# A change to a kernel

A Trainium2 kernel in Tile. Each change is traced through the code before it is run; then its result is given, and at the end why.

## The inputs

From the reference program:

~~~python
D_MODEL = 1024
BATCH = 1
SEQ = 256
DEPTH = 2
GRID_W = 64
CTX_LEN = 256
N_MIXERS = 2
N_HEADS = 16
HEAD_DIM = D_MODEL // N_HEADS
NA_KH = 8
NA_KW = 16
SWA_KV_HEADS = 4
SWA_GROUP = N_HEADS // SWA_KV_HEADS
SWA_WINDOW = 128
SWA_BLOCK = 128
D_FF = 4 * D_MODEL
ROPE_BASE = 10000.0
NORM_EPS = 1e-6
NEG_INF = -1e30
N_NA_LAYERS = (DEPTH + 1) // 2
N_SWA_LAYERS = DEPTH // 2
DEPTH_2 = 1
ATTN_HEADS = 8
ATTN_QK_DIM = 32
ATTN_V_DIM = 2 * ATTN_QK_DIM
ATTN_WIDTH = ATTN_HEADS * ATTN_V_DIM
Q_BLOCK = 128
SSM_HEADS = 16
SSM_HEAD_DIM = 64
SSM_WIDTH = SSM_HEADS * SSM_HEAD_DIM
SSM_GROUPS = 2
SSM_HEADS_PER_GROUP = SSM_HEADS // SSM_GROUPS
SSM_STATE = 128
CONV_WIDTH = 4
CHUNK = 128
MIX_WIDTH = ATTN_WIDTH + SSM_WIDTH
D_FF_2 = 2816
EPS = 1e-6
Q_COLS = ATTN_HEADS * 2 * ATTN_QK_DIM
K_COLS = ATTN_HEADS * 2 * ATTN_QK_DIM
V_COLS = ATTN_WIDTH
Z_COLS = SSM_WIDTH
XBC_COLS = SSM_WIDTH + 2 * SSM_GROUPS * SSM_STATE
DT_COLS = SSM_HEADS
_drawn_inputs = setup_inputs
def setup_inputs(seed=0):
    out = dict(first_inputs(seed))
    for name, value in second_inputs(seed + 1).items():
        if name != "x":
            out[name + "_2"] = value
    return out
def setup_inputs(seed=0):
    import zlib
    import numpy as np
    out = dict(_drawn_inputs(seed))
    spreads = {}
    factors = {'g_mix': 8.0,
     'g_mlp': 3.343,
     'na_q_gain': 8.0,
     'na_k_gain': 8.0,
     'na_rpb': 8.0,
     'swa_q_gain': 8.0,
     'swa_k_gain': 8.0,
     'swa_sink': 8.0,
     'lambda_q1_2': 8.0,
     'lambda_k1_2': 200.0,
     'lambda_q2_2': 3.113,
     'lambda_k2_2': 200.0,
     'attn_subln_g_2': 26.432,
     'conv_b_2': 30.272,
     'ffn2_pre_g_2': 8.783,
     'ffn2_post_g_2': 17.737,
     'ffn1_pre_g_2': 8.0,
     'ffn1_post_g_2': 8.0,
     'mix_pre_g_2': 6.567,
     'dt_bias_2': 4.598,
     'a_log_2': 5.909,
     'd_skip_2': 8.0,
     'ssm_norm_g_2': 24.672,
     'mix_post_g_2': 8.0}
    for name, (base, spread) in spreads.items():
        noise = np.random.default_rng([zlib.crc32(name.encode()), seed]).standard_normal(out[name].shape)
        drawn = base * np.exp(spread * noise) if base else spread * noise
        out[name] = __import__('jax').numpy.asarray(drawn.astype(out[name].dtype))
    for name, factor in factors.items():
        out[name] = (out[name] * factor).astype(out[name].dtype)
    return out
~~~

## The kernel

This version passes the check below. Parts that the changes do not touch are left out, as marked.

~~~python
from contextlib import ExitStack
import numpy as np
import concourse.bass as bass
import concourse.tile as tile
from concourse import mybir
from concourse.masks import make_identity
F32 = mybir.dt.float32
F32R = mybir.dt.float32r
AF = mybir.ActivationFunctionType
ALU = mybir.AluOpType
AX = mybir.AxisListType.X
PSUM = bass.MemoryType.PSUM
DRAM = bass.MemoryType.DRAM
P = 128
D = 1024
KD = D // P
# ... lines 17 to 20 left out
def run(gen):
    for _ in gen:
# ... lines 23 to 42 left out
class Kernel:
    def __init__(self, ctx, tc, I, out, phases):
        self.tc = tc
        self.nc = tc.nc
        self.I = I
        self.out = out
        pool = lambda name, bufs=1, **kw: ctx.enter_context(tc.tile_pool(name=name, bufs=bufs, **kw))
# ... lines 50 to 52 left out
        self.rawp = pool("rawp", 4)
        self.hip = pool("hip", 3)
# ... lines 55 to 57 left out
        self.gap = pool("gap", 2)
# ... lines 59 to 62 left out
        self.to = pool("to", 4)
        self.sm = pool("sm", 6)
        self.sq = pool("sq", 1)
# ... lines 66 to 74 left out
        self.lo_cycle = "v"
        self.phases = phases
        self.uh = self.up.tile([P, KD, 512], F32R, name="uh")
        self.ul = self.up.tile([P, KD, 512], F32R, name="ul")
# ... lines 79 to 82 left out
        if "l0" in phases:
            self.lo_cycle = LC[0]
            self.layer0()
        if "l1" in phases:
            self.lo_cycle = LC[1]
            self.layer1()
        self.lo_cycle = "v"
        if "f1" in phases:
            self.ffn("ffn1")
        if "mix" in phases:
            self.lo_cycle = LC[2]
            self.mix()
            self.lo_cycle = "v"
# ... lines 96 to 99 left out
    def tl(self, pool, shape, dtype, tag):
        self.n += 1
        return pool.tile(shape, dtype, tag=tag, name=f"{tag}_{self.n}")
# ... lines 103 to 131 left out
    def home(self, kind):
        if kind == "b":
            return self.big(), self.big()
        a, b, m, n = (self.op, self.op, "oh", "ol") if kind == "o" else (self.hip, self.lop, "hi", "lo")
        return self.tl(a, [P, 1024], F32R, m), self.tl(b, [P, 1024], F32R, n)
    def split(self, raw, a, b, kind="h"):
        nc = self.nc
        hi, lo = (d.rearrange("p (a b) -> p a b", a=a) for d in self.home(kind))
        self.hi_copy(hi, raw)
        self.nlo = getattr(self, "nlo", -1) + 1
        pool = self.lo_cycle[self.nlo % len(self.lo_cycle)] == "p"
        self.tt(pool, lo, raw, hi.bitcast(F32), ALU.subtract)
        return hi, lo
    def hi_copy(self, hi, raw):
        if self.queue:
            behind = self.queue.pop(0)
            if behind:
                with self.tc.issue_after(behind.ins):
# ... lines 150 to 163 left out
    def setup(self, phases):
        nc, I = self.nc, self.I
# ... lines 166 to 172 left out
        self.ctx = self.xp.tile([P, 2, D], F32, name="ctx")
        if "l1" in phases and "l0" not in phases:
            for t in range(2):
                nc.sync.dma_start(self.ctx[:, t, :], I["ctx"][0, t * P : (t + 1) * P, :])
        self.ident = c([P, P], "ident")
        make_identity(nc, self.ident)
        self.identr = c([P, P], "identr", F32R)
        nc.vector.tensor_copy(self.identr, self.ident)
        self.mhalf = c([P, 32], "mhalf")
        nc.gpsimd.memset(self.mhalf, -0.5)
        csil = self.tmp2()[:16, :P]
        nc.scalar.activation(csil, crow, AF.Silu)
        pt = self.pa()
        nc.tensor.transpose(pt[:, :16], csil, self.ident[:16, :16])
        self.cvec = c([P, KD, 32], "cvec")
        nc.gpsimd.memset(self.cvec, 0.0)
        nc.vector.tensor_copy(self.cvec[:, :, 0:2], pt[:, :16].rearrange("p (v k) -> p k v", v=2))
        rows = self.tmp2()[:, :P]
        nc.gpsimd.memset(rows, 0.0)
        r = 0
# ... lines 193 to 205 stand in the diff
        self.cols = c([P, P], "cols")
        nc.vector.tensor_copy(self.cols, pt[:, :P])
        self.modc = [c([P, 48, 2], f"modc{l}") for l in range(2)]
    def col(self, name, n=8, off=0):
        r = self.col_at[name] + off
        return self.cols[:, r : r + n]
    def bcast(self, ap1d, n, name=None):
        t = self.cst.tile([P, n], F32, name=name) if name else self.tmp2()[:, :n]
        self.nc.sync.dma_start(t, ap1d.broadcast_to([P, n]))
        return t
    def ada(self, l, r, groups=(0, 1, 2, 3)):
        nc, I = self.nc, self.I
        ng = len(groups)
        at = lambda g: slice(r * 2048 + g * 512, r * 2048 + g * 512 + 512)
# ... lines 220 to 226 stand in the diff
            for h in range(0, ng, 2):
                w = self.raw(2, 512)
# ... lines 229 to 238 stand in the diff
                    ps[32 * j : 32 * j + 32, :],
                    self.cvec[:, k, :],
                    raws[j // 2][:, j % 2, :],
                    start=k == 0,
                    stop=k == KD - 1,
# ... lines 244 to 249 stand in the diff
        if r > 0:
            dr = self.tl(self.drp, [4, 2, 512], F32, "dr")
            for g in ((0, 1) if r == 1 else (2, 3)):
                nc.sync.dma_start(dr[g], row[32 * g : 32 * g + 2, :])
            self.garow[(l, r)] = dr
        pt = self.pa()
        pv = pt.rearrange("p (b g w) -> p g b w", b=4, g=4)
        for b in range(4):
            nc.tensor.transpose(pt[:, b * P : b * P + n], row[:n, b * P : (b + 1) * P], self.ident[:n, :n])
        mv = self.modc[l][:, r * 16 : r * 16 + 16, :].rearrange("p (g b) v -> p g b v", g=4)
        if ng == 4:
            nc.vector.tensor_copy(mv, pv[:, :, :, 0:2])
        else:
            for j, g in enumerate(groups):
                nc.vector.tensor_copy(mv[:, g], pv[:, j, :, 0:2])
        yield
    def gate(self, l, r, v):
        t = self.tl(self.gap, [P, D], F32, "ga")
        dr = self.garow[(l, r)]
        g0 = 0 if r == 1 else 2
        for h in range(2):
            self.nc.sync.dma_start(t[:, h * 512 : h * 512 + 512], dr[g0 + h, v : v + 1, :].broadcast_to([P, 512]))
        return t
    def modscale(self, l, which, k0=0, k1=KD):
        ft = (8 if which == "mix" else 32) + k0
        n = k1 - k0
        t = self.small(2 * n).rearrange("p (k v) -> p k v", v=2)
        g = self.col("g_mix" if which == "mix" else "g_mlp", n, 8 * l + k0)
        self.nc.vector.scalar_tensor_tensor(
# ... lines 279 to 281 left out
            g.unsqueeze(2).broadcast_to([P, n, 2]),
# ... lines 283 to 291 left out
    def norm_rows(self, st):
        nc = self.nc
        xt = (self.x, self.ctx)[st]
# ... lines 295 to 309 left out
    def norm_cols(self, st, xn, scale, bias, k2s=range(KD // 2)):
        nc = self.nc
        uh, ul = self.uh, self.ul
        for k2 in k2s:
            pt = self.pa()
            for kk in range(2):
                for t in range(2):
                    k = 2 * k2 + kk
                    nc.tensor.transpose(
                        pt[:, (kk * 2 + t) * P : (kk * 2 + t + 1) * P], xn[t][:, k * P : (k + 1) * P], self.ident
                    )
            t32 = self.tmp2()
            for kk in range(2):
                k = 2 * k2 + kk
                cs = slice(kk * 256, kk * 256 + 256)
                last = nc.scalar.activation(t32[:, cs], pt[:, cs], AF.Identity, scale=scale(k), bias=bias(k))
            t3 = t32.rearrange("p (k n) -> p k n", k=2)
            hv = uh[:, 2 * k2 : 2 * k2 + 2, st * 256 : st * 256 + 256]
            lv = ul[:, 2 * k2 : 2 * k2 + 2, st * 256 : st * 256 + 256]
            nc.vector.tensor_copy(hv, t3)
            self.tt(k2 % 2, lv, t3, hv.bitcast(F32), ALU.subtract)
        return last
# ... lines 332 to 341 left out
    def row_norm(self, name):
        g = self.tl(self.gap, [P, D], F32, "ga")
        self.nc.sync.dma_start(g, self.I[name][0:1, :].broadcast_to([P, D]))
        return g
    def norm_tile(self, t, g):
# ... lines 347 to 355 left out
        nc.vector.tensor_reduce(tot, q, AX, ALU.add)
        r = self.rstd(tot, 1, False)
        xn = self.tmp4()
        for h in range(2):
            cs = slice(h * 512, h * 512 + 512)
            nc.vector.scalar_tensor_tensor(xn[:, cs], self.x[:, t, cs], r, g[:, cs], ALU.mult, ALU.mult)
            pt = self.pa()
            for b in range(4):
                k = 4 * h + b
                nc.tensor.transpose(pt[:, b * P : (b + 1) * P], xn[:, k * P : (k + 1) * P], self.ident)
            pv = pt.rearrange("p (k n) -> p k n", k=4)
            hv = self.uh[:, 4 * h : 4 * h + 4, t * P : (t + 1) * P]
            last = nc.scalar.copy(hv, pv)
            nc.vector.tensor_tensor(
                self.ul[:, 4 * h : 4 * h + 4, t * P : (t + 1) * P], pv, hv.bitcast(F32), ALU.subtract
            )
        return last
    def mm3(self, ps, sh, sl, mh, ml, first, last):
# ... lines 374 to 380 stand in the diff
        if fresh:
            banks = [(bank or self.pg)() for _ in range(ntp)]
            if ps is not None:
                ps.extend(banks)
        else:
            banks = ps
        ks = list(ks)
        for j in range(0, len(ks), 4):
            kk = ks[j : j + 4]
            n = len(kk)
            w = self.raw(4, 256)
            for src, c0 in pieces:
                nc.sync.dma_start(
                    w[:, :n, c0 : c0 + src.shape[1]],
                    src[kk[0] * P : (kk[0] + n) * P, :].rearrange("(k p) f -> p k f", p=P),
                )
            hi, lo = self.split(w[:, :n], 4, 256) if n == 4 else self.split_part(w, 4, 256, n)
            if bank:
                yield
            for tp in range(ntp):
                for i in range(2):
                    o = banks[tp][:, i * 256 : i * 256 + 256]
                    for m, k in enumerate(kk):
                        sh, sl = lhs(k, 2 * tp + i)
                        first = fresh and j == 0 and m == 0 and i == 0
                        last = close and j + m == len(ks) - 1
                        mm = nc.tensor.matmul
                        mm(o, sh, hi[:, m, :], start=first, stop=False, skip_group_check=True)
                        mm(o, sh, lo[:, m, :], start=False, stop=False, skip_group_check=True)
                        mm(o, sl, hi[:, m, :], start=False, stop=last, skip_group_check=True)
                yield
        if close:
            for tp in range(ntp):
                emit(tp, banks[tp])
                yield
    def gemm_wide(self, src, nk, lhs, banks, emit):
        nc = self.nc
        ps = [bank() for bank in banks]
        for k0 in range(0, nk, 2):
            hi, lo = self.wide_piece(src, k0)
            for t in range(len(ps)):
                for m in range(2):
                    sh, sl = lhs(k0 + m, t)
                    self.mm3(ps[t], sh, sl, hi[:, m, :], lo[:, m, :], k0 + m == 0, k0 + m == nk - 1)
                if k0 == nk - 2:
                    emit(t, ps[t])
                yield
    def wide_piece(self, src, k0, kind="h"):
        w = self.raw(2, 512)
        self.nc.sync.dma_start(w, src[k0 * P : (k0 + 2) * P, :].rearrange("(k p) f -> p k f", p=P))
        return self.split(w, 2, 512, kind)
    def gemm_tail(self, src, nk, lhs, banks, emit, kinds, per=1):
        hold = len(kinds)
        ps = [bank() for bank in banks]
        held = []
# ... lines 436 to 442 stand in the diff
                continue
            hi, lo = self.wide_piece(src, k0)
# ... lines 445 to 455 stand in the diff
    def gemm_short(self, src, nk, lhs, ntok, emit):
        nc = self.nc
        w = self.raw(2, 512)
        nc.sync.dma_start(w[:, :nk], src.rearrange("(k p) f -> p k f", p=P))
        hi, lo = self.split(w, 2, 512)
        for t in range(ntok):
            ps = self.pg()
            for k in range(nk):
                sh, sl = lhs(k, t)
                self.mm3(ps, sh, sl, hi[:, k, :], lo[:, k, :], k == 0, k == nk - 1)
            emit(t, ps)
            yield
    def gemm_tok(self, src, lhs, ntok, emit, lead=1):
        nc = self.nc
        ps = [self.pg() for _ in range(ntok)]
        held = []
        for k0 in range(0, KD, 2):
            w = self.raw(2, 512)
            nc.sync.dma_start(w, src[k0 * P : (k0 + 2) * P, :].rearrange("(k p) f -> p k f", p=P))
            held.append((k0, *self.split(w, 2, 512)))
            if len(held) < lead:
# ... lines 477 to 488 stand in the diff
            yield
    def split_part(self, raw, a, b, kn):
        nc = self.nc
        hi = self.tl(self.hip, [P, 1024], F32R, "hi").rearrange("p (a b) -> p a b", a=a)
        lo = self.tl(self.lop, [P, 1024], F32R, "lo").rearrange("p (a b) -> p a b", a=a)
        self.hi_copy(hi[:, :kn], raw[:, :kn])
        nc.vector.tensor_tensor(lo[:, :kn], raw[:, :kn], hi[:, :kn].bitcast(F32), ALU.subtract)
        return hi, lo
    def gemm_feat_tile(self, src, rhs, ntok, pool=None):
        nc = self.nc
        w = self.raw(KD, P)
        nc.sync.dma_start(w, src.rearrange("(k p) f -> p k f", p=P))
        hi, lo = self.split(w, KD, P)
        uh, ul = rhs
        ps = (pool or self.pg)()
        for k in range(KD):
            self.mm3_feat(ps[:, :ntok], hi[:, k, :], lo[:, k, :], uh[:, k, :ntok], ul[:, k, :ntok], k)
        return ps
    def mm3_feat(self, ps, hi, lo, a, b, k):
        nc = self.nc
        nc.tensor.matmul(ps, hi, a, start=k == 0, stop=False)
        nc.tensor.matmul(ps, hi, b, start=False, stop=False)
        nc.tensor.matmul(ps, lo, a, start=False, stop=k == KD - 1)
    def gemm_feat_lead(self, srcs):
        nc = self.nc
        tiles = []
        for src in srcs:
            w = self.raw(KD, P)
            nc.sync.dma_start(w, src.rearrange("(k p) f -> p k f", p=P))
            tiles.append((*self.split(w, KD, P), self.pas()))
        for st in range(2):
            cs = slice(st * 256, st * 256 + 256)
            for hi, lo, ps in tiles:
                for k in range(KD):
                    a, b = self.uh[:, k, cs], self.ul[:, k, cs]
                    mm = nc.tensor.matmul
                    mm(ps[:, cs], hi[:, k, :], a, start=k == 0 and st == 0, stop=False, skip_group_check=True)
                    mm(ps[:, cs], lo[:, k, :], a, start=False, stop=False, skip_group_check=True)
                    mm(ps[:, cs], hi[:, k, :], b, start=False, stop=k == KD - 1, skip_group_check=True)
        return [ps for _, _, ps in tiles]
    def lead_tok(self, srcs, kinds):
        nc = self.nc
        pieces = []
        for src in srcs:
            for j in (0, 4):
                w = self.raw(4, 256)
                nc.sync.dma_start(w, src[j * P : (j + 4) * P, :].rearrange("(k p) f -> p k f", p=P))
                pieces.append(self.split(w, 4, 256, kinds[len(pieces)]))
        n = 256 * len(srcs)
# ... lines 538 to 552 stand in the diff
                if t == 0:
                    outs.append(self.pas())
                for j in range(2):
                    c0 = i * 256 + j * P
                    nc.tensor.transpose(
                        outs[i][:, j * 256 + t * P : j * 256 + (t + 1) * P], tok[:, c0 : c0 + P], self.ident
                    )
        return [[o[:, j * 256 : j * 256 + 256] for o in outs] for j in range(2)]
    def residual(self, gate, last=False, fast=False):
        nc = self.nc
        n = len(gate)
        sq = [self.squares(i, 2) for i in range(n)] if last else None
        def emit_at(c):
            def emit(t, ps):
                st = t // 2
                cs = slice(c * 512, c * 512 + 512)
                xv = (self.x, self.ctx)[st][:, t % 2, cs]
                y = self.tmp2()
                nc.vector.tensor_tensor(y, ps, gate[st][:, cs], ALU.mult)
                self.tt(not (last and (fast or t % 2)), xv, xv, y, ALU.add)
                if last:
# ... lines 574 to 576 left out
    def stack_pair(self, dst_h, dst_l, src, dup):
        nc = self.nc
        H = src.shape[1]
        if dup:
            s2 = src.unsqueeze(2).broadcast_to([P, H, 2, 64])
# ... lines 582 to 586 left out
    def transpose_out(self, src, dsts, t, eng):
# ... lines 588 to 592 left out
        for i, d in enumerate(dsts):
# ... lines 594 to 596 left out
    def headnorm(self, ps, H, n32, extra=None):
        nc = self.nc
        w = H * 64
        sq = self.tmp2()
# ... lines 601 to 604 left out
        nc.vector.tensor_tensor(
            n32.rearrange("p (h d) -> p h d", h=H),
            ps.rearrange("p (h d) -> p h d", h=H),
            r.unsqueeze(2).broadcast_to([P, H, 64]),
# ... lines 609 to 615 left out
    def softmax_T(self, ps, n, pth, ptl, qt, nkt, bias=None, sink=None):
# ... lines 617 to 656 left out
        ps = self.pa()
# ... lines 658 to 664 left out
    def attend(self, q, kh, kl, vs, oh, ol, pair, lane, o32, key0, bias=None, sink=None, tok0=0):
# ... lines 666 to 670 left out
        else:
            pth, ptl = (self.tmp4(F32R).rearrange("p (k n) -> p k n", k=4) for _ in range(2))
        for qt in range(2):
            ps = self.pscore()
            qs = q[:, tok0 + qt * P : tok0 + (qt + 1) * P]
            nc.tensor.matmul(ps[:, :n], qs, kh[:, key0:], start=True, stop=False)
            nc.tensor.matmul(ps[:, :n], qs, kl[:, key0:], start=False, stop=True)
            self.softmax_T(ps, n, pth, ptl, qt, nkt, bias(qt) if bias else None, sink)
            yield
        self.pv(pth, ptl, vs, o32, lane)
        if lane == 1:
            hv = oh[:, pair, tok0 : tok0 + 256]
            nc.scalar.copy(hv, o32)
            nc.vector.tensor_tensor(ol[:, pair, tok0 : tok0 + 256], o32, hv.bitcast(F32), ALU.subtract)
        yield
    def otiles(self):
        oh = self.tl(self.op, [P, 1024], F32R, "oh").rearrange("p (a n) -> p a n", a=2)
        ol = self.tl(self.op, [P, 1024], F32R, "ol").rearrange("p (a n) -> p a n", a=2)
        return oh, ol
# ... lines 690 to 697 stand in the diff
        nc.vector.scalar_tensor_tensor(gqk, gq, 0.125, gk, ALU.mult, ALU.mult)
        Tb = self.phase_const()
        nc.gpsimd.memset(Tb, 0.0)
        M = self.cst.tile([P, 6, 64], F32, name="namask")
        nc.gpsimd.memset(M, 0.0)
        for half in range(2):
            hp = slice(half * 64, half * 64 + 64)
            nc.gpsimd.affine_select(
                M[hp, :, 16:64], M[hp, :, 16:64], [[0, 6], [-1, 48]], ALU.is_ge, NEG, base=7 - 16, channel_multiplier=1
            )
            nc.gpsimd.affine_select(
                M[hp, :, 0:48], M[hp, :, 0:48], [[0, 6], [1, 48]], ALU.is_ge, NEG, base=8, channel_multiplier=-1
            )
        self.Tb = [Tb[:, o : o + 384].rearrange("p (a b) -> p a b", b=64) for o in (0, 640)]
        mc = self.modc[0]
        uh, ul = self.uh, self.ul
        lhs = lambda k, t: (uh[:, k, t * P : (t + 1) * P], ul[:, k, t * P : (t + 1) * P])
        xn = [self.norm_rows(st) for st in range(2)]
# ... lines 716 to 727 left out
        def qk(p, ks=range(KD), held=None, close=True):
            st = {nm: self.big() for nm in ("q", "kh", "kl")} if close else None
            G[p] = st
            def emit(tp, ps):
# ... lines 732 to 737 left out
                nc.gpsimd.tensor_tensor(q3, q3, gqk.unsqueeze(1).broadcast_to([P, 4, 64]), ALU.mult)
                v4 = lambda x: x.rearrange("p (h a d) -> p h a d", h=4, a=2)
                qs, k1, k2 = self.tmp2(F32R), self.tmp2(F32R), self.tmp2(F32R)
                self.stack_pair(v4(qs), None, q3, False)
                self.stack_pair(v4(k1), v4(k2), raw[:, 256:].rearrange("p (h d) -> p h d", d=64), True)
                for i, (x, nm) in enumerate(((qs, "q"), (k1, "kh"), (k2, "kl"))):
# ... lines 744 to 750 left out
            yield from self.gemm_pack(
                [(w[:, c : c + 128], 0), (w[:, 1024 + c : 1152 + c], 128)], ks, lhs, 2, emit, held, close, None if held is None else self.pg
            )
        def vgemm(g, ks=range(KD), held=None, close=True):
# ... lines 755 to 765 left out
            bank = None if held is None else self.pscore
            yield from self.gemm_pack([(src, 0)], ks, lhs, 2, emit, held, close, bank)
        def table(h):
            T = self.Tb[h % 2]
# ... lines 770 to 780 left out
        def attn(p):
# ... lines 782 to 786 left out
            for lane in range(2):
# ... lines 788 to 792 left out
                T = tables[h]
                def bias(qt, T=T):
                    at = T.offset + (128 if qt == 0 else 0)
                    b = bass.AP(T.tensor, at, [list(T.ap[0]), [Tb.offset + 384 - at, 2], [1, 256]])
# ... lines 797 to 804 left out
        def wo(g):
# ... lines 806 to 809 left out
            lo = lambda k, t: (oh[:, k, t * P : (t + 1) * P], ol[:, k, t * P : (t + 1) * P])
            em = self.residual([gates[0], gates[1]], g == 3)
            gens = [
                self.gemm_short(
                    I["na_wo"][0][g * 256 : (g + 1) * 256, c * 512 : c * 512 + 512], 2, lo, 4, em(c)
# ... lines 815 to 818 left out
            for st in range(2):
                for gen in gens:
                    for _ in range(2):
# ... lines 822 to 851 left out
        self.mlp(0, self.uh, self.ul, 4)
    def mlp(self, l, uh, ul, ntt):
        self.lo_cycle = "v"
        nc, I = self.nc, self.I
# ... lines 856 to 859 left out
        NQ = 4
        FQ = DFF1 // P // NQ
        def up(q, H):
            first = [self.gemm_feat_lead([w1[:, f * P : f * P + P] for f in range(2)])] if q == 0 and ntt == 4 else None
            for f in range(FQ):
                c0 = (q * FQ + f) * P
                if first and f < 2:
                    ps = first[0][f]
                else:
                    ps = self.gemm_feat_tile(w1[:, c0 : c0 + P], (uh, ul), ntok, self.pas)
# ... lines 870 to 879 left out
        def down(q, H):
            lhs = lambda k, t: tuple(a[:, k % per, t * P : (t + 1) * P] for a in H[k // per])
            last = q == NQ - 1
            em = self.residual(gates, last, True)
            for c in range(2):
                src = w2[q * FQ * P : (q + 1) * FQ * P, c * 512 : c * 512 + 512]
                if ntt == 2:
                    banks = [self.pg] * 2
                else:
                    banks = (MB0, MB1)[c]
                    banks = [{"g": self.pg, "a": self.pa, "s": self.pscore}[b] for b in banks]
                if not (c and last):
                    yield from self.gemm_wide(src, FQ, lhs, banks, em(c))
                elif ntt == 2:
                    nxt = "ffn1_pre_g_2" if "f1" in self.phases else None
                    yield from self.gemm_tail(src, FQ, lhs, banks, self.closing(em(c), nxt), T1)
                else:
# ... lines 897 to 902 left out
                    yield from self.gemm_tail(src, FQ, lhs, banks, emit, T0, 2)
        for q in range(NQ):
            H = []
            run(up(q, H))
            run(down(q, H))
    def layer1(self):
        nc, I = self.nc, self.I
# ... lines 910 to 922 left out
        for i, nm in enumerate(("rope_cos", "rope_sin")):
# ... lines 924 to 926 left out
        for i, (nm, g) in enumerate((("q", gqs), ("k", gk))):
            A, B = r64(2 + 2 * i), r64(3 + 2 * i)
            nc.vector.tensor_tensor(A, rope["rope_cos"], g.unsqueeze(1).broadcast_to([P, 2, 64]), ALU.mult)
# ... lines 930 to 956 left out
        uh, ul = self.uh, self.ul
        lhs = lambda k, t: (uh[:, k, t * P : (t + 1) * P], ul[:, k, t * P : (t + 1) * P])
        w = I["swa_wqkv"][0]
        def ropeit(n32, nm):
# ... lines 961 to 964 left out
            for s in range(2):
                for a in range(2):
                    Bv = B.rearrange("p t (a s f) -> p t a s f", a=2, s=2)[:, :, a, s, :]
                    nc.gpsimd.tensor_tensor(
                        v5(t2)[:, :, :, a, s, :],
                        v5(n32)[:, :, :, a, 1 - s, :],
                        Bv.unsqueeze(2).broadcast_to([P, 2, 4, 16]),
                        ALU.mult,
                    )
            nc.vector.tensor_tensor(v(n32), v(n32), A.unsqueeze(2).broadcast_to([P, 2, 4, 64]), ALU.mult)
# ... lines 975 to 978 left out
        def emit_k(tp, ps):
# ... lines 980 to 984 left out
            else:
                r3 = raw.rearrange("p (h d) -> p h d", h=8)
                nc.vector.tensor_tensor(r3, r3, gk.unsqueeze(1).broadcast_to([P, 8, 64]), ALU.mult)
            for t in range(2):
                k1 = self.tmp2(F32R)
                k2 = self.tmp2(F32R)
                self.stack_pair(
                    k1.rearrange("p (h a d) -> p h a d", h=4, a=2),
# ... lines 993 to 996 left out
                self.transpose_out(k1, kh, 2 * tp + t, 0)
# ... lines 998 to 1005 left out
        def qgemm(c):
# ... lines 1007 to 1025 left out
            yield from self.gemm_pack([(w[:, c * 256 : c * 256 + 256], 0)], range(KD), lhs, 1, emit)
        O = {}
        def attn(g):
# ... lines 1029 to 1031 left out
            for pair in range(2):
                o32 = self.otile()
                for lane in range(2):
                    hh = 2 * pair + lane
                    q = Q[g].rearrange("p (h n) -> p h n", h=4)[:, hh]
                    sl = lambda a: a[g // 2].rearrange("p (h n) -> p h n", h=2)[:, g % 2]
                    v = vt[g // 2].rearrange("p (t h d) -> p t h d", t=4, h=2)
                    yield from self.attend(
                        q,
                        sl(kh),
                        sl(kl),
                        [v[:, t, g % 2] for t in range(4)],
                        oh,
                        ol,
                        2 * (g % 2) + pair,
                        lane,
                        o32,
                        0,
                        lambda qt: (M[qt], lambda ps: ps),
                        sink[:, 4 * g + hh : 4 * g + hh + 1],
                    )
        gates = []
        def wo(j):
            if not gates:
                gates.append(self.gate(1, 1, 0))
            oh, ol = O[j]
# ... lines 1058 to 1064 stand in the diff
        run(self.gemm_pack([(w[:, 1024:1280], 0)], range(KD), lhs, 2, emit_k))
        run(self.gemm_pack([(w[:, 1280:1536], 0)], range(KD), lhs, 2, emit_v))
        weave(attn(0), braid(chain(qgemm(1), qgemm(2)), self.ada(1, 1), 6, 9), 12, 15)
        weave(attn(1), qgemm(3), 12, 3)
        weave(attn(2), wo(0), 12, 8)
        weave(attn(3), self.ada(1, 2), 12, 9)
        run(wo(1))
        self.mod_norms(1, "mlp")[0]()
        self.mlp(1, self.uh, self.ul, 2)
    def post_norm(self, name, factor, last=False):
        nc = self.nc
        g = self.tl(self.gap, [P, D], F32, "ga")
        nc.sync.dma_start(g, self.I[name][0:1, :].broadcast_to([P, D]))
        ssq = self.small(6).rearrange("p (t c) -> p t c", t=2)
        nc.gpsimd.memset(ssq[:, :, 2], EPS)
        ys = [self.tmp4(), self.tmp4()]
        def block(c, t, ps):
            cs = slice(c * 512, c * 512 + 512)
# ... lines 1083 to 1085 left out
        sqs = None if last else self.squares(0, 2)
        def emit_last(t, ps):
# ... lines 1088 to 1091 left out
            for h in range(2):
# ... lines 1093 to 1095 left out
                if last:
# ... lines 1097 to 1110 left out
    def enter(self, name):
# ... lines 1112 to 1116 left out
        return self.uh, self.ul
    def ffn(self, pre):
        nc, I = self.nc, self.I
        wg, wu, wd = (I[f"{pre}_{n}_2"][0] for n in ("w_gate", "w_up", "w_down"))
        uh, ul = self.enter(f"{pre}_pre_g_2")
        em = self.post_norm(f"{pre}_post_g_2", 0.5, pre == "ffn2")
        NF = DFF2 // P
        H = []
        first = self.lead_tok([wg[:, :256], wu[:, :256]], LT1 if pre == "ffn1" else LT2)
        for f in range(NF):
            c0 = f * P
            if f < 2:
                pgt, put = first[f]
            else:
                pgt = self.gemm_feat_tile(wg[:, c0 : c0 + P], (uh, ul), 256, self.pg)
                put = self.gemm_feat_tile(wu[:, c0 : c0 + P], (uh, ul), 256, self.pas)
            if f < 8:
                H.append((uh[:, f, 256:512], ul[:, f, 256:512]))
            else:
                if f % 4 == 0:
                    hb = [self.big().rearrange("p (f n) -> p f n", f=4) for _ in range(2)]
# ... lines 1138 to 1145 left out
        lhs = lambda k, t: tuple(a[:, t * P : (t + 1) * P] for a in H[k])
        run(self.gemm_wide(wd[:, 0:512], NF, lhs, [self.pg] * 2, em(0)))
        nxt = "mix_pre_g_2" if pre == "ffn1" and "mix" in self.phases else None
        run(self.gemm_tail(wd[:, 512:1024], NF, lhs, [self.pg] * 2, self.closing(em(1), nxt), T2))
    def mix(self):
        nc, I = self.nc, self.I
# ... lines 1152 to 1173 left out
        pc1, pc2 = self.ctx[:, 0, :], self.ctx[:, 1, :]
# ... lines 1175 to 1183 left out
        uh, ul = self.enter("mix_pre_g_2")
        lhs = lambda k, t: (uh[:, k, t * P : (t + 1) * P], ul[:, k, t * P : (t + 1) * P])
        QT = [(uh, ul)[j // 8][:, j % 8, 256:512] for j in range(16)]
        KT4 = [self.big() for _ in range(4)]
        KT = [KT4[j // 4].rearrange("p (h n) -> p h n", h=4)[:, j % 4] for j in range(16)]
        xst = [self.big(F32) for _ in range(2)]
        xdt = [self.big(F32) for _ in range(2)]
        b3 = lambda ap, n=8: ap.unsqueeze(2).broadcast_to([P, n, 64])
        dtt = c([P, 2, 16], "dtt")
        at = c([P, 2, 16], "at")
        def dtgemm():
            wr = self.raw(KD, 16)
            nc.sync.dma_start(wr, w[:, 4096:4112].rearrange("(k p) f -> p k f", p=P))
            hi, lo = (
                self.tl(p, [P, 1024], F32R, n).rearrange("p (a b) -> p a b", a=KD)[:, :, :16]
                for p, n in ((self.hip, "hi"), (self.lop, "lo"))
            )
            nc.scalar.copy(hi, wr)
            nc.vector.tensor_tensor(lo, wr, hi.bitcast(F32), ALU.subtract)
            v = self.small(32)
            ps = self.pg()
            for k in range(KD):
                self.mm3_feat(ps[:16, :256], hi[:, k, :], lo[:, k, :], uh[:, k, :256], ul[:, k, :256], k)
# ... lines 1207 to 1212 left out
            nc.vector.tensor_tensor(
                v.rearrange("p (t h) -> p t h", t=2),
                pt[:, :32].rearrange("p (t h) -> p t h", t=2),
                dtb.unsqueeze(1).broadcast_to([P, 2, 16]),
# ... lines 1217 to 1238 left out
            nc.vector.scalar_tensor_tensor(
                at, dtt, -1.0, na.unsqueeze(1).broadcast_to([P, 2, 16]), ALU.mult, ALU.mult
# ... lines 1241 to 1246 left out
        def xbc():
            for f4 in (2, 0, 1):
                xT = BC if f4 == 2 else self.tmp4().rearrange("p (a n) -> p a n", a=4)
                for i4 in range(4):
                    f = 4 * f4 + i4
                    ps = self.gemm_feat_tile(w[:, 2560 + f * P : 2688 + f * P], (uh, ul), 256, self.pg)
# ... lines 1253 to 1289 left out
        def ssd():
            psm = self.pa()
            nc.tensor.matmul(psm[:, 0:32], LE, at.rearrange("p t h -> p (t h)"), start=True, stop=True)
            nc.tensor.matmul(psm[:, 32:48], GT, at[:, 0, :], start=True, stop=True)
# ... lines 1294 to 1304 left out
            nc.vector.tensor_tensor(
                cbm, pcb.rearrange("p (i n) -> p i n", i=4), LE.unsqueeze(1).broadcast_to([P, 4, P]), ALU.mult
# ... lines 1307 to 1326 left out
        def ssd_out(g):
            if True:
                for ck in range(2):
                    cs = slice(g * 512, g * 512 + 512)
                    atts = []
                    for hq in range(2):
                        h0 = g * 8 + hq * 4
                        am = self.ptile()[:, :512].rearrange("p (h n) -> p h n", h=4)
                        nc.gpsimd.tensor_tensor(
                            am,
                            LE.unsqueeze(1).broadcast_to([P, 4, P]),
                            at[:, ck, h0 : h0 + 4].unsqueeze(2).broadcast_to([P, 4, P]),
# ... lines 1339 to 1343 left out
                        nc.vector.tensor_tensor(
                            am, am, cbm[:, 2 * ck + g, :].unsqueeze(1).broadcast_to([P, 4, P]), ALU.mult
# ... lines 1346 to 1376 left out
        def emit_q(isq):
            def emit(t, ps):
# ... lines 1379 to 1383 left out
                for half in range(2):
# ... lines 1385 to 1387 left out
                    src = src.unsqueeze(2).broadcast_to([P, 8, 2, 32])
                    hi = v[:, :, 0, :, :] if isq else v[:, :, :, 0, :]
                    lo = v[:, :, 1, :, :] if isq else v[:, :, :, 1, :]
                    nc.scalar.copy(hi, src)
                    nc.vector.tensor_tensor(lo, src, hi.bitcast(F32), ALU.subtract)
                    for j in range(2):
# ... lines 1394 to 1398 left out
                        if isq:
                            dv = (uh, ul)[j0 // 8][:, j0 % 8 : j0 % 8 + 4, 256 + t * P : 256 + (t + 1) * P]
# ... lines 1401 to 1408 left out
        def zgemm(cc):
            if True:
                c0 = 1536 + cc * 512
# ... lines 1412 to 1417 left out
                yield from self.gemm_tok(w[:, c0 : c0 + 512], lhs, 2, emit)
        mo = self.tl(self.op, [P, 1024], F32R, "oh").rearrange("p (k n) -> p k n", k=4)
        ml = self.tl(self.op, [P, 1024], F32R, "ol").rearrange("p (k n) -> p k n", k=4)
        def diff():
            osb = self.tmp2()
            for h in range(8):
# ... lines 1424 to 1428 left out
                for qt in range(2):
                    nk = P * (qt + 1)
                    ps = self.pscore()
                    s = self.ptile()[:, : 2 * nk].rearrange("p (i n) -> p i n", i=2)
                    nm = self.small(2)
                    sums = self.small(2)
                    for i in range(2):
                        j = 2 * h + i
                        o = ps[:, i * nk : (i + 1) * nk]
                        nc.tensor.matmul(o, QT[j][:, qt * P : (qt + 1) * P], KT[j][:, :nk], start=True, stop=True)
                    for i in range(2):
                        nc.vector.tensor_tensor_reduce(
                            out=s[:, i, :],
                            in0=ps[:, i * nk : (i + 1) * nk],
                            in1=dh[:, 256 - nk :],
# ... lines 1444 to 1481 left out
                nc.vector.tensor_tensor(o3, o3, subg.unsqueeze(1).broadcast_to([P, 8, 64]), ALU.mult)
# ... lines 1483 to 1486 left out
                else:
                    last.append(o)
        last = []
        def sub_out(o, k0):
# ... lines 1491 to 1494 left out
                hv = mo[:, k0 : k0 + 2, :].rearrange("p k (t n) -> p t k n", t=2)
                nc.scalar.copy(hv, pv)
                nc.vector.tensor_tensor(
                    ml[:, k0 : k0 + 2, :].rearrange("p k (t n) -> p t k n", t=2), pv, hv.bitcast(F32), ALU.subtract
                )
        ng = self.col("ssm_norm_g_2")
        sh = [self.cpair() for _ in range(4)]
        slo = [self.big().rearrange("p (k n) -> p k n", k=4) for _ in range(2)]
        def gnorm(ck, g):
# ... lines 1504 to 1520 left out
            for j in range(2):
                hv = sh[2 * g + j][:, :, ck * P : (ck + 1) * P]
                t2 = t3[:, 2 * j : 2 * j + 2, :]
                nc.vector.tensor_copy(hv, t2)
                nc.gpsimd.tensor_tensor(
                    slo[g][:, 2 * j : 2 * j + 2, ck * P : (ck + 1) * P], t2, hv.bitcast(F32), ALU.subtract
                )
        def mlhs(k, t):
            ts_ = slice(t * P, (t + 1) * P)
            if k < 4:
                return mo[:, k, ts_], ml[:, k, ts_]
            return sh[(k - 4) // 2][:, k % 2, ts_], slo[(k - 4) // 4][:, k % 4, ts_]
        run(self.gemm_tok(w[:, 0:512], lhs, 2, emit_q(True), LEAD))
        run(self.gemm_tok(w[:, 512:1024], lhs, 2, emit_q(False)))
        run(self.gemm_tok(w[:, 1024:1536], lhs, 2, emit_v))
        em = self.post_norm("mix_post_g_2", 1.0)
        banks = {}
        def piece(c, t, kb, w):
            if kb == 0:
# ... lines 1540 to 1546 stand in the diff
                w_ = load(c, kb)
                for t in range(2):
                    piece(c, t, kb, w_)
                    yield
        def finish():
            fin = self.closing(em(1), nxt)
# ... lines 1553 to 1562 stand in the diff
        weave(chain(gnorms(0), ssd_out(1)), chain(zgemm(1), part(0), part(1)), 8, 18)
        self.lo_cycle = "v"
        weave(gnorms(1), chain(part(2), part(3)), 2, 8)
        run(finish())
def rope_tables():
    t = np.arange(256)
    inv = np.float32(10000.0) ** (-np.arange(16, dtype=np.float32) / np.float32(16))
    pos = np.stack([t // 64, t % 64], 1).astype(np.float32)
    ang = (pos[:, :, None] * inv.astype(np.float32)).astype(np.float32)
    cos, sin = np.cos(ang), np.sin(ang)
    c = np.stack([cos, cos], 2).reshape(256, 64)
    s = np.stack([-sin, sin], 2).reshape(256, 64)
    return np.ascontiguousarray(c, np.float32), np.ascontiguousarray(s, np.float32)
LC = ("v", "vvp", "vp")
CN = "p"
MB0 = "ggga"
MB1 = "ssag"
# ... lines 1580 to 1587 stand in the diff
MW = (26, 36)
OWN = 'hhbb'
PHASES = ("l0", "l1", "f1", "mix", "f2")
def build(tc, I, out, phases=PHASES):
    with ExitStack() as ctx:
        Kernel(ctx, tc, I, out, phases)
_OUT = ((1, 256, 1024), "float32")
def kernel(**inputs):
    import concourse.bacc as _bacc
    import concourse.tile as _tile
    from concourse import mybir as _mybir
    from concourse.bass_utils import run_bass_kernel_spmd as _run
    inputs = dict(inputs)
    inputs["rope_cos"], inputs["rope_sin"] = rope_tables()
    inputs["na_rpb_flipped"] = np.asarray(inputs.pop("na_rpb"))[..., ::-1]
    nc = _bacc.Bacc("TRN2", target_bir_lowering=False, num_devices=1)
    arrays, aps = {}, {}
    for name, value in inputs.items():
# ... lines 1606 to 1614 left out
~~~

## The check

Each version is built for the chip and then run in the instruction-level simulator with its race detector on. The run must end, and the outputs must be finite and agree with the reference within bounds. A version can fail by a data race, a semaphore race, a deadlock, NaN or inf, wrong values, a read of memory that it has not written, or a refusal by the build. The simulator fills memory that was never written with NaN and refuses most reads of bytes that still belong to an earlier tile. Tile gives a tile its slot at its first write; tiles of one tag take their slots in the order in which the code first writes them, while other ready work may be reordered; a deadlock over slots is found when the kernel is built. The race detector takes semaphore waits and drains, with what follows from them, as order. Queue order serves between TensorE's matmuls and transposes, except in the row-tile case below; on another engine it does not order a compute instruction's write after an earlier compute instruction's read, whatever the distance. It also counts as data races, when nothing orders them, two engines on one PSUM bank and 32-partition quadrant, reads included; two matmuls from different row tiles of one tiling mode into one bank and quadrant; and two Pool instructions in which different Q7 cores both read or both write the same 16 partitions, the cores being counted from each operand's start partition. A wait on an engine's compute instruction covers its earlier compute instructions. Most reads of SBUF or PSUM bytes last written under another tensor's name are refused, padding included.

## Change 1, to the kernel above

~~~diff
--- before.py
+++ after.py
@@ -193,13 +193,13 @@
         self.col_at = {}
         for name in ("g_mix", "g_mlp", "ffn1_pre_g_2", "mix_pre_g_2", "ffn2_pre_g_2", "ssm_norm_g_2"):
             n = I[name].shape[0] * 8
-            nc.sync.dma_start(rows[r : r + n, :], I[name].rearrange("l (k p) -> (l k) p", p=P))
+            nc.scalar.dma_start(rows[r : r + n, :], I[name].rearrange("l (k p) -> (l k) p", p=P))
             self.col_at[name] = r
             r += n
-        nc.sync.dma_start(rows[r : r + 48, :], I["conv_w_2"][0].rearrange("w (k p) -> (w k) p", p=P))
+        nc.scalar.dma_start(rows[r : r + 48, :], I["conv_w_2"][0].rearrange("w (k p) -> (w k) p", p=P))
         self.col_at["conv_w"] = r
         r += 48
-        nc.sync.dma_start(rows[r : r + 12, :], I["conv_b_2"].rearrange("o (k p) -> (o k) p", p=P))
+        nc.scalar.dma_start(rows[r : r + 12, :], I["conv_b_2"].rearrange("o (k p) -> (o k) p", p=P))
         self.col_at["conv_b"] = r
         pt = self.pa()
         nc.tensor.transpose(pt[:, :P], rows, self.ident)
@@ -220,7 +220,7 @@
         brow = self.tmp2()
         nc.gpsimd.memset(brow, 0.0)
         for j, g in enumerate(groups):
-            nc.sync.dma_start(brow[32 * j : 32 * j + 2, :], I["ada_b"][l : l + 1, at(g)].broadcast_to([2, 512]))
+            (nc.scalar if l + r == 0 else nc.sync).dma_start(brow[32 * j : 32 * j + 2, :], I["ada_b"][l : l + 1, at(g)].broadcast_to([2, 512]))
         ps = self.pg()
         for k in range(KD):
             raws = []
@@ -229,10 +229,10 @@
                 rows = I["ada_w"][l, k * P : (k + 1) * P, :]
                 if groups[h + 1] == groups[h] + 1:
                     c0 = r * 2048 + groups[h] * 512
-                    nc.sync.dma_start(w, rows[:, c0 : c0 + 1024].rearrange("p (g n) -> p g n", g=2))
+                    dma = nc.sync.dma_start(w, rows[:, c0 : c0 + 1024].rearrange("p (g n) -> p g n", g=2))
                 else:
                     for i in range(2):
-                        nc.sync.dma_start(w[:, i, :], rows[:, at(groups[h + i])])
+                        dma = nc.sync.dma_start(w[:, i, :], rows[:, at(groups[h + i])])
                 raws.append(w)
             for j in range(ng):
                 nc.tensor.matmul(
@@ -244,6 +244,7 @@
                     skip_group_check=True,
                 )
             yield
+        self.last_dma = dma
         n = 32 * ng
         row = self.tmp2()
         nc.vector.tensor_tensor(row[:n], ps[:n], brow[:n], ALU.add)
@@ -374,7 +375,7 @@
         nc = self.nc
         nc.tensor.matmul(ps, sh, mh, start=first, stop=False)
         nc.tensor.matmul(ps, sh, ml, start=False, stop=False)
-        nc.tensor.matmul(ps, sl, mh, start=False, stop=last)
+        return nc.tensor.matmul(ps, sl, mh, start=False, stop=last)
     def gemm_pack(self, pieces, ks, lhs, ntp, emit, ps=None, close=True, bank=None):
         nc = self.nc
         fresh = not ps
@@ -436,7 +437,8 @@
         def piece(t, k0, hi, lo):
             for m in range(2):
                 sh, sl = lhs(k0 + m, t)
-                self.mm3(ps[t], sh, sl, hi[:, m, :], lo[:, m, :], k0 + m == 0, k0 + m == nk - 1)
+                mm = self.mm3(ps[t], sh, sl, hi[:, m, :], lo[:, m, :], k0 + m == 0, k0 + m == nk - 1)
+            return mm
         for k0 in range(0, nk, 2):
             if k0 >= nk - 2 * hold:
                 held.append((k0, *self.wide_piece(src, k0, kinds[len(held)])))
@@ -445,11 +447,14 @@
             for t in range(len(ps)):
                 piece(t, k0, hi, lo)
                 yield
+        before = None
         for t0 in range(0, len(ps), per):
             for k0, hi, lo in held:
                 for t in range(t0, t0 + per):
-                    piece(t, k0, hi, lo)
+                    with self.tc.issue_after(before.ins) if before else ExitStack():
+                        end = piece(t, k0, hi, lo)
                     yield
+            before = end
             for t in range(t0, t0 + per):
                 emit(t, ps[t])
             yield
@@ -477,12 +482,15 @@
                 continue
             lead = 1
             for t in range(ntok):
-                for k1, hi, lo in held:
-                    for kk in range(2):
-                        k = k1 + kk
-                        sh, sl = lhs(k, t)
-                        self.mm3(ps[t], sh, sl, hi[:, kk, :], lo[:, kk, :], k == 0, k == KD - 1)
-                    yield
+                ks = [(k1 + kk, hi[:, kk, :], lo[:, kk, :]) for k1, hi, lo in held for kk in range(2)]
+                for k, hi, lo in ks:
+                    sh, _ = lhs(k, t)
+                    nc.tensor.matmul(ps[t], sh, hi, start=k == 0, stop=False)
+                    nc.tensor.matmul(ps[t], sh, lo, start=False, stop=False)
+                for k, hi, lo in ks:
+                    _, sl = lhs(k, t)
+                    nc.tensor.matmul(ps[t], sl, hi, start=False, stop=k == KD - 1)
+                yield
             held = []
         for t in range(ntok):
             emit(t, ps[t])
@@ -538,15 +546,17 @@
         outs = []
         for t in range(2):
             ps = self.pg()
-            for i, (hi, lo) in enumerate(pieces):
-                o = ps[:, i // 2 * 256 : i // 2 * 256 + 256]
-                for m in range(4):
-                    k = i % 2 * 4 + m
-                    sh, sl = (a[:, k, t * P : (t + 1) * P] for a in (self.uh, self.ul))
+            for i, part in [(i, part) for i in range(len(srcs)) for part in range(2)]:
+                o = ps[:, i * 256 : i * 256 + 256]
+                for k in range(KD):
+                    hi, lo = (w[:, k % 4, :] for w in pieces[2 * i + k // 4])
+                    u = (self.uh, self.ul)[part][:, k, t * P : (t + 1) * P]
                     mm = nc.tensor.matmul
-                    mm(o, sh, hi[:, m, :], start=i == 0 and m == 0, stop=False, skip_group_check=True)
-                    mm(o, sh, lo[:, m, :], start=False, stop=False, skip_group_check=True)
-                    mm(o, sl, hi[:, m, :], start=False, stop=k == KD - 1, skip_group_check=True)
+                    if part == 0:
+                        mm(o, u, hi, start=i == 0 and k == 0, stop=False, skip_group_check=True)
+                        mm(o, u, lo, start=False, stop=False, skip_group_check=True)
+                    else:
+                        mm(o, u, hi, start=False, stop=k == KD - 1, skip_group_check=True)
             tok = self.tmp2()
             nc.scalar.copy(tok[:, :n], ps[:, :n])
             for i in range(len(srcs)):
@@ -690,8 +700,9 @@
     def layer0(self):
         nc, I = self.nc, self.I
         run(self.ada(0, 0, (0, 2)))
-        for t in range(2):
-            nc.sync.dma_start(self.ctx[:, t, :], I["ctx"][0, t * P : (t + 1) * P, :])
+        with self.tc.issue_after(self.last_dma.ins):
+            for t in range(2):
+                nc.sync.dma_start(self.ctx[:, t, :], I["ctx"][0, t * P : (t + 1) * P, :])
         gq = self.bcast(I["na_q_gain"][0:1, :], 64)
         gk = self.bcast(I["na_k_gain"][0:1, :], 64)
         gqk = self.cst.tile([P, 64], F32, name="gqk")
@@ -1058,7 +1069,7 @@
             lo = lambda k, t: (oh[:, k, t * P : (t + 1) * P], ol[:, k, t * P : (t + 1) * P])
             em = self.residual(gates, j == 1, True)
             for c in range(2):
-                self.lo_cycle = "p" if j == 1 else LC[1]
+                self.lo_cycle = "p" if j else LC[1]
                 src = I["swa_wo"][0][j * 512 : (j + 1) * 512, c * 512 : c * 512 + 512]
                 yield from self.gemm_wide(src, 4, lo, [self.pg] * 2, em(c))
         run(qgemm(0))
@@ -1540,7 +1551,8 @@
                 banks[c, t] = (self.pscore if (c, t) == (1, 1) else self.pg)()
             for m in range(2):
                 k = 2 * kb + m
-                self.mm3(banks[c, t], *mlhs(k, t), w[0][:, m, :], w[1][:, m, :], k == 0, k == 11)
+                mm = self.mm3(banks[c, t], *mlhs(k, t), w[0][:, m, :], w[1][:, m, :], k == 0, k == 11)
+            return mm
         load = lambda c, kb: self.wide_piece(I["w_out_2"][0][:, c * 512 : c * 512 + 512], 2 * kb, OWN[2 * c + kb - 4] if kb > 3 else "h")
         def part(kb, cs=range(2)):
             for c in cs:
@@ -1553,10 +1565,12 @@
             ws = [(c, kb, load(c, kb)) for c in range(2) for kb in (4, 5)]
             for t in range(2):
                 for c, kb, w_ in ws:
-                    piece(c, t, kb, w_)
+                    with self.tc.issue_after(end.ins) if t else ExitStack():
+                        mm = piece(c, t, kb, w_)
                     if kb == 5:
                         (fin if c else em(0))(t, banks[c, t])
                     yield
+                end = mm
         nxt = "ffn2_pre_g_2" if "f2" in self.phases else None
         weave(diff(), chain(dtgemm(), xbc(), braid(ssd(), zgemm(0), 5, 10), ssd_out(0)), *MW)
         sub_out(last[0], 2)
@@ -1580,8 +1594,8 @@
 T0 = 'bh'
 T1 = "bb"
 T2 = "bo"
-LT1 = "hhhh"
-LT2 = "hhhh"
+LT1 = "obhh"
+LT2 = "bhhh"
 NQ_ = 4
 NI_ = 2
 LEAD = 3
~~~

### Trace

1. The hunks in order.
 - setup: the loads of `rows` (an [P,128] tmp2 view) move from `nc.sync` to `nc.scalar`.
 - ada: the `brow` loads go to `nc.scalar` when `l + r == 0`; the weight DMA is kept in `dma`, then in `self.last_dma`.
 - mm3 returns its third matmul.
 - gemm_tail: `piece` returns `mm`; each later group of tokens is traced under `issue_after(before.ins)`.
 - gemm_tok: per token, all sh matmuls come first, then all sl matmuls; one yield per token.
 - lead_tok: matmuls regrouped by source and part.
 - layer0: the ctx loads are traced under `issue_after(self.last_dma.ins)`.
 - wo: `j == 1` becomes `j`.
 - mix: `piece` returns `mm`; in `finish`, t = 1 is traced after `end`.
 - LT1 becomes "obhh" and LT2 "bhhh" (tags oh, ol, hi, lo and the `big` tiles).

2. setup. Does a scalar-queue DMA meet the memset or the transpose unordered? `nc.gpsimd.memset(rows, 0.0)` writes first, the loads overwrite, and `nc.tensor.transpose(pt[:, :P], rows, self.ident)` reads. All are accesses to one pool tile, so Tile generates the semaphores from its access history, whichever queue issues. The Trainium skill's DMA page allows plain copies from ACT. Rows: 16 + 16 + 8 + 8 + 8 + 8 = 64, + 48 = 112, + 12 = 124, within 128; rows 124 to 127 keep the memset zeros. ACT's earlier `csil` activation does not depend on these loads. Closed.

3. ada. For `run(self.ada(0, 0, (0, 2)))`, ng = 2 and `at` gives columns 0..511 and 1024..1535. The memset of `brow` covers [P,512]; the two DMAs write rows 0..1 and 32..33; `brow[:n]` with n = 64 is read by `row` on Vector. The same tile carries the dependencies. Is `dma` bound? `groups[1] == groups[0] + 1` is 2 == 1, false, so the `else` loop binds it for i = 0, 1 in each of 8 trips; with four groups the first branch binds it. `self.last_dma = dma` stands after the loop.

4. layer0. The generator has been exhausted by `run`, so `last_dma` is the k = 7, i = 1 load on SP. The two ctx loads are on SP too and later in program order, so the edge runs forward. Could the last weight load depend on ctx? It needs one of 4 raw slots, released by matmuls reading `cvec` and raw tiles; none reads ctx. No cycle.

5. mm3 and gemm_tail. The three matmuls are unchanged. `piece` leaves m = 0..1 with the m = 1 result. T0 = 'bh', per = 2, four banks: first group t = 0, 1 with `before` None, so a plain `ExitStack()`. It runs both held pieces and ends on the second piece at t = 1. Then t = 2, 3 get edges to that matmul. T1 and T2, per = 1: t = 1 follows the end of t = 0. The conditional is the whole context expression, and the yield is outside the `with`.

6. Can that edge close a cycle over slots? The matmul `end` needs the held pieces and ps[0..1]. The held pieces are written before any group, so nothing in the first group waits for a slot that the second frees. An emit of the first group may want a PSUM slot held by ps[2] or ps[3], but the edge ties the later matmuls to `end`, not to that emit, so they can proceed. `closing` and the emit for T0 are left out; the edge names no instruction from them. Accumulation: `k0 + m == 0` starts each bank in the first loop, nk = 8 or 22, so held pieces never start a bank. Closed.

7. gemm_tok with LEAD = 3: held covers k = 0..5, `ks` has six entries. Per token 12 sh matmuls run, k = 0 with start, then six sl matmuls. The next trip has k = 6, 7: four sh, two sl, stop at k = 7. The sums are the same three products per k, 24 matmuls in all. The Trainium skill's PSUM page says start clears the bits of the whole bank; each ps[t] is its own pg bank, so only the first k = 0 matmul clears. Three held `hi` tiles fit hip's 3 slots, and k = 6's slot is freed by the sl matmuls, which do not need k = 6. With lead = 1, held has one piece, so one yield per token equals the old count and zgemm's weave does not move.

8. lead_tok. Pieces for two sources: index 0, 1 for source 0 (k 0..3, 4..7), 2, 3 for source 1; `pieces[2 * i + k // 4]` with `k % 4` matches. First trip: i = 0, part 0, k = 0, start, columns 0..255. Middle: i = 0, part 1, k = 7, stop. Then i = 1, part 0, k = 0 has no start: its bits in columns 256..511 were cleared by the first matmul, so it overwrites, then adds. Last: i = 1, part 1, k = 7. uh·hi, uh·lo and ul·hi are each there once. Values hold.

9. Homes. Does "obhh" or "bhhh" exhaust a tag? The h pieces fall from four to two or three, against hip's 3 slots, so less reordering is needed than before. The 'o' pair is [P,1024] F32R, rearranged to 4 × 256; 'b' returns two `big()` tiles, also viewed as 4 × 256. The latest earlier oh/ol users are layer1's O tiles, read by `wo` before ffn1 begins. The `big` pair is done after lead_tok's t = 1 matmuls, before the first `hb` at f = 8; at f = 8, 12, 16, 20 eight tiles arise, and T2's 'b' already makes ten live at the tail. The pool counts are left out, but the lead pair adds nothing to that peak, and layer 1's earlier tiles have their readers upstream. Tile orders reuse of each slot.

10. wo: j is 0 or 1, so `"p" if j` is identical.

11. mix. `finish` loads four pieces: OWN 'hhbb', two hi and two big pairs. t = 0 runs all four; `end = mm` is c = 1, kb = 5. At t = 1 `end` is bound and the matmuls follow it. The t = 0 matmuls need only t = 0 banks, loaded pieces and the `mlhs` operands, written earlier; `em(0)` and `fin` stand outside the `with`. The edge only fixes TensorE's order.

12. Weighing. No step leaves a fault. The riskiest new accesses are the regrouped matmuls sharing one bank in lead_tok, closed by `start=i == 0 and k == 0` in part 0 only, and the new homes, closed by the last readers upstream. The residual risk is a slot deadlock through hidden pool counts. The forecast is that it passes.

Verdict before the run: it passes the check (chance of passing: 88 in 100).

### Result

The version passed the check.

## Why change 1 passed

A near version deadlocked:

~~~text
DeadlockException: Deadlock detected!
Tile o32_2843_14204 (needed by I-14205, InstTensorScalarPtr from kernel.py::1436) is waiting for a slot of tag 'o32' of pool 'to' (bufs=4); all of that tag's slots are held by o32_2709_13459, o32_2739_13608, o32_2773_13809, o32_2802_13977.
Tile hi_2296_11064 (needed by I-11066, InstTensorCopy from kernel.py::152) is waiting for a slot of tag 'hi' of pool 'hip' (bufs=3); all of that tag's slots are held by hi_2287_11046, hi_2290_11052, hi_2293_11058.
[cut]
~~~

From that version to this one (the hunks that bear on the fault; 5 others are left out):

~~~diff
--- before.py
+++ after.py
@@ -546,16 +547,15 @@
         for t in range(2):
             ps = self.pg()
-            for part in range(2):
-                for i, (hi, lo) in enumerate(pieces):
-                    o = ps[:, i // 2 * 256 : i // 2 * 256 + 256]
-                    for m in range(4):
-                        k = i % 2 * 4 + m
-                        u = (self.uh, self.ul)[part][:, k, t * P : (t + 1) * P]
-                        mm = nc.tensor.matmul
-                        if part == 0:
-                            mm(o, u, hi[:, m, :], start=i == 0 and m == 0, stop=False, skip_group_check=True)
-                            mm(o, u, lo[:, m, :], start=False, stop=False, skip_group_check=True)
-                        else:
-                            mm(o, u, hi[:, m, :], start=False, stop=k == KD - 1, skip_group_check=True)
+            for i, part in [(i, part) for i in range(len(srcs)) for part in range(2)]:
+                o = ps[:, i * 256 : i * 256 + 256]
+                for k in range(KD):
+                    hi, lo = (w[:, k % 4, :] for w in pieces[2 * i + k // 4])
+                    u = (self.uh, self.ul)[part][:, k, t * P : (t + 1) * P]
+                    mm = nc.tensor.matmul
+                    if part == 0:
+                        mm(o, u, hi, start=i == 0 and k == 0, stop=False, skip_group_check=True)
+                        mm(o, u, lo, start=False, stop=False, skip_group_check=True)
+                    else:
+                        mm(o, u, hi, start=False, stop=k == KD - 1, skip_group_check=True)
             tok = self.tmp2()
             nc.scalar.copy(tok[:, :n], ps[:, :n])
@@ -1594,6 +1595,6 @@
 T1 = "bb"
 T2 = "bo"
-LT1 = "hhhh"
-LT2 = "hhhh"
+LT1 = "obhh"
+LT2 = "bhhh"
 NQ_ = 4
 NI_ = 2
~~~

The easiest place to break is `lead_tok`, where four weight pieces are needed for t = 0 and again for t = 1, while `hip` has three slots. `LT1 = "obhh"` takes two `hi` tiles and `LT2 = "bhhh"` takes three, so the tag `hi` needs no early release inside `lead_tok`; the slot counts of the other homes are left out.

The near version had "hhhh" in both and ran `for part in range(2):` outside the pieces. Its message shows a fourth `hi` tile, hi_2296_11064, waiting on hi_2287, hi_2290 and hi_2293. The names step by 3, which fits one raw, one `hi` and one `lo` per piece, so these are likely four consecutive `lead_tok` pieces. Piece 0's last t = 0 read, in part 1, came after piece 3's part 0 matmul in the same bank, and piece 3 needed piece 0's slot.

The first kernel also had "hhhh". There each piece finished all its products for a token before the next piece, so t = 1, in another bank, could use pieces 0 to 2 and release them before piece 3. The new source-by-source order likewise finishes pieces 0 and 1 early. Which of the two edits would suffice alone is not run. The o32 wait belongs to later instructions and is likely a consequence. The deciding rule is the slot count, from the code and the message.

On a chip. No chip run of this version is shown, and a pass in the simulator leaves that open.

The trace in hindsight. The forecast was right. Step 9 decided it: "The h pieces fall from four to two or three, against hip's 3 slots" recounts correctly, two for "obhh" and three for "bhhh". Step 8 proved the sums of the new order but did not ask what that order means for slot release, and step 12 ranked bank bits above it. The pool count of `big` in step 9 and `closing` in step 6 rested on left-out lines; the pass settles both doubts for the build, and the residual deadlock doubt of step 12.

To carry over. When matmuls into one bank are regrouped so that a weight tile's last read moves behind the first read of a later tile of the same tag, count the tiles of that tag alive at once against the pool's bufs. A kernel that passes with more tiles than slots may rest on an early release that the new order removes.
